# A change to a kernel

A Trainium2 kernel in raw Bass. Each change is traced through the code before it is run; then its result is given, and at the end why.

## The inputs

From the reference program:

~~~python
D_MODEL = 1024
BATCH = 1
SEQ = 256
DEPTH = 2
HEAD_DIM = 64
MOBA_HEADS = 8
MOBA_BLOCK = 256
MOBA_TOPK = 3
MOBA_Q_CHUNK = 32
SSM_D_INNER = D_MODEL
SSM_HEADDIM = 64
SSM_HEADS = SSM_D_INNER // SSM_HEADDIM
SSM_GROUPS = 4
SSM_STATE = 128
SSM_CONV = 4
SSM_CHUNK = 128
DT_MIN = 0.001
DT_MAX = 0.1
A_INIT_MAX = 16.0
DIL_HEADS = D_MODEL // HEAD_DIM
DIL_BRANCHES = ((128, 1), (512, 4), (2048, 16))
DIL_BLOCK = 128
REL_BUCKETS = 32
REL_MAX_DIST = 2048
REL_HEADS = max(MOBA_HEADS, DIL_HEADS)
FFN_DENSE = 2816
N_EXPERTS = 8
MOE_TOPK = 2
FFN_EXPERT = 3584
DEEPNORM_ALPHA = (2.0 * DEPTH) ** 0.25
DEEPNORM_BETA = (8.0 * DEPTH) ** -0.25
LN_EPS = 1e-5
RMS_EPS = 1e-5
N_EVEN = (DEPTH + 1) // 2
N_ODD = DEPTH // 2
MOBA_W = MOBA_HEADS * HEAD_DIM
SSM_BC = SSM_GROUPS * SSM_STATE
SSM_XBC = SSM_D_INNER + 2 * SSM_BC
EVEN_SPLITS = (MOBA_W, 2 * MOBA_W, 3 * MOBA_W, 3 * MOBA_W + SSM_D_INNER, 3 * MOBA_W + SSM_D_INNER + SSM_XBC)
EVEN_MIX = MOBA_W + SSM_D_INNER
~~~

The reference program's inputs, by name, type and shape:

~~~text
x: float32 [1, 256, 1024]
rel_bias: float32 [32, 16]
ln_mix_g: float32 [2, 1024]
ln_mix_b: float32 [2, 1024]
ln_ffn_g: float32 [2, 1024]
ln_ffn_b: float32 [2, 1024]
even_w_in: float32 [1, 1024, 4624]
even_conv_w: float32 [1, 4, 2048]
even_conv_b: float32 [1, 2048]
even_dt_bias: float32 [1, 16]
even_A_log: float32 [1, 16]
even_D: float32 [1, 16]
even_norm_g: float32 [1, 1024]
even_w_out: float32 [1, 1536, 1024]
ffn_w_in: float32 [1, 1024, 5632]
ffn_w_down: float32 [1, 2816, 1024]
odd_w_qkv: float32 [1, 1024, 3072]
odd_w_out: float32 [1, 1024, 1024]
moe_router: float32 [1, 1024, 8]
moe_w_in: float32 [1, 8, 1024, 7168]
moe_w_down: float32 [1, 8, 3584, 1024]
~~~

## The kernel

This version passes the check below. Parts that the changes do not touch are left out, as marked.

~~~python
import math
from contextlib import ExitStack, contextmanager
import numpy as np
import concourse.bass as bass
from concourse import mybir
F32 = mybir.dt.float32
F32R = mybir.dt.float32r
BF16 = mybir.dt.bfloat16
ALU = mybir.AluOpType
ACT = mybir.ActivationFunctionType
AX_X = mybir.AxisListType.X
P = 128
SEQ = 256
D = 1024
TT = SEQ // P
KC = D // P
HD = 64
EH = 8
OH = 16
SH = 16
SG = 4
CONV = 4
XBC_T = 16
FFN = 2816
NE = 8
FE = 3584
BUCKETS = 32
ALPHA = (2.0 * 2) ** 0.25
EPS = 1e-5
QSCALE = HD ** -0.5
MASKED = -1.0e30
RAW = 6
CUT = 3
UNIT = 2048
FFN_STEPS = FFN // 256
FE_STEPS = FE // 512
ROUNDS = SEQ // P
C_ID, C_UP, C_ONE, C_SU, C_JROW, C_REV, C_IDX, C_IDX8 = 0, 128, 256, 384, 512, 640, 768, 776
C_W = 784
# ... lines 40 to 62 left out
class Tally:
    def __init__(self, n=0):
        self.n = n
        self.loops = []
    def at(self, back=0):
        v = self.n - back
        for i, k in self.loops:
            v = i * k + v
        return v
    def up(self, k=1):
        self.n += k
        return self.at()
    def started(self, back=0):
        return bool(self.loops) or self.n - back > 0
@contextmanager
def rounds(eng, count, steps):
    first = {t: t.n for t in steps}
    with eng.Fori(0, count) as i:
        for t, k in steps.items():
            t.loops.append((i, k))
        yield i
    for t, k in steps.items():
        assert t.n - first[t] == k, (t.n - first[t], k)
        t.n = first[t] + k * count
        t.loops.pop()
def trunk(nc, x, rel_bias, ln_mix_g, ln_mix_b, ln_ffn_g, ln_ffn_b, even_w_in, even_conv_w,
# ... lines 89 to 91 left out
    with ExitStack() as ctx:
        def sb(name, shape, dt=F32):
            return ctx.enter_context(nc.sbuf_tensor(name, shape, dt))
        def sem(name):
            return ctx.enter_context(nc.semaphore(name))
# ... lines 97 to 104 left out
        con = sb("con", [P, C_W])
        zt = sb("zt", [P, 512], BF16)
        arena = sb("arena", [P, 17200])
        rel33 = sb("rel33", [BUCKETS + 1, OH])
# ... lines 109 to 123 left out
        l1 = sb("l1", [P, 8, TT])
        rot = sb("rot", [P, NE, 4])
        rtm = sb("rtm", [P, NE, 4])
        cj = sb("cj", [P, 1])
        def area(at, n, **kw):
            return arena[:, at:at + n]
        ident = con[:, C_ID:C_ID + P]
        upper = con[:, C_UP:C_UP + P]
# ... lines 132 to 136 left out
        PADW = SEQ + CONV - 1
# ... lines 138 to 175 left out
        ps = ctx.enter_context(nc.psum_tensor("ps", [P, 8, 512], F32))
        table = nc.dram_tensor("bias_by_distance", [2, OH, 512], F32, kind="Internal").ap()
# ... lines 178 to 220 left out
        ln_sd = sem("ln_sd")
        x_new = sem("x_new")
        dve_seq = sem("dve_seq")
        h_ps = sem("h_ps")
# ... lines 225 to 229 left out
        rt_ps = sem("rt_ps")
        rt_dve = sem("rt_dve")
        rt_act = sem("rt_act")
        pm_sb = sem("pm_sb")
# ... lines 234 to 237 left out
        pmT_sb = sem("pmT_sb")
        down_ps = sem("down_ps")
        yh = sem("yh")
        yl = sem("yl")
        sc_ps = sem("sc_ps")
        sc_add = sem("sc_add")
        zeroed = sem("zeroed")
        done = sem("done")
        EVEN = [("v", 1024), ("z", 1536), ("z", 2048), ("k", 512), ("q", 0),
                ("x", 2560), ("x", 3072), ("x", 3584), ("x", 4096)]
        ODD = [("k", 1024), ("k", 1536), ("q", 0), ("q", 512), ("v", 2048), ("v", 2560)]
        PIECES = {"v": 2, "z": 2, "k": 2, "q": 4, "x": 2}
        pieces = [PIECES[k] for k, _ in EVEN + ODD]
        pieces_by = [sum(pieces[:n + 1]) for n in range(len(pieces))]
        TRANSPOSED = "kqx"
        def groups(heads):
            return ([(0, list(range(h, h + 4))) for h in range(0, heads, 4)]
                    + [(1, list(range(h, h + 2))) for h in range(0, heads, 2)])
        TR_BANKS = [[4, 5, 6, 7], [4, 5, 6, 7, 4, 5], [4, 5, 6, 7], [4, 5, 6, 7], [0, 1, 2, 3], [0, 1, 2, 3]]
        TR_BEFORE = [sum(len(b) for b in TR_BANKS[:n]) for n in range(7)]
        OUT_BANKS = [0, 0, 4]
        block = ctx.enter_context(nc.Block())
        @block.sync
        def _(sp):
            unit = Tally()
            def load(src, chunks):
                slot = unit.n % RAW
                if unit.started(RAW - 1) and (unit.loops or unit.n >= RAW):
                    sp.wait_ge(lo_done, unit.at(RAW - 1))
                dst = raw[:, slot, :].rearrange("p (k n) -> p k n", k=chunks)
                sp.dma_start(dst, src).then_inc(raw_in[slot], 16)
                unit.up()
# ... lines 270 to 278 left out
            def ffn_in(c):
                load(f_in[:, :, bass.ds(c, 256)], KC)
                load(f_in[:, :, bass.ds(c + FFN, 256)], KC)
# ... lines 282 to 296 left out
            def up_block(e, c):
                for half in range(2):
                    load(e_in[:, bass.ds(e, 1), 4 * half:4 * half + 4, bass.ds(c, 512)]
                         .rearrange("p e k n -> p (e k) n"), 4)
            def down_block(e, k):
                for half in range(2):
                    load(e_dn[:, bass.ds(e, 1), bass.ds(k + 2 * half, 2), :]
                         .rearrange("p e k n -> p (e k) n"), 2)
            with rounds(sp, ROUNDS, {unit: 42 * NE}):
                with rounds(sp, NE, {unit: 42}) as e:
# ... lines 307 to 312 left out
                    down_block(e, 4 * (FE_STEPS - 1))
            sp.wait_ge(x_new, 4 * TT)
            sp.dma_start(out[0].rearrange("(t p) c -> p t c", p=P), xn[:, :, :]).then_inc(done, 16)
            sp.wait_ge(done, 16)
        @block.gpsimd
        def _(pool):
            def everywhere(src, n):
                return bass.AP(src.tensor, src.offset, [[0, P], [1, n]])
# ... lines 321 to 332 left out
            pool.memset(xp, 0.0).then_inc(set_up, 1)
            pool.memset(zt[:, :], 0.0).then_inc(set_up, 1)
            pool.wait_ge(tab_sb, 2)
            pool.dma_start(table.rearrange("l h s -> h l s"), tbs).then_inc(tab_out, 16)
# ... lines 337 to 347 left out
            for n, (g, b) in enumerate(((ln_ffn_g[0], ln_ffn_b[0]), (ln_mix_g[1], ln_mix_b[1]), (ln_ffn_g[1], ln_ffn_b[1]))):
                pool.wait_ge(x_new, TT * (n + 1))
                pool.dma_start(gb[:, 0, :], everywhere(g, D)).then_inc(par_in, 16)
                pool.dma_start(gb[:, 1, :], everywhere(b, D)).then_inc(par_in, 16)
        @block.scalar
        def _(act):
            unit = Tally()
            def hi():
                n = unit.n
                turn = 16 * (n // RAW + 1)
                for i, k in unit.loops:
                    turn = i * (16 * k // RAW) + turn
                act.wait_ge(raw_in[n % RAW], turn)
                if unit.loops or n >= CUT:
                    act.wait_ge(w_used, unit.at(CUT - 1))
                act.activation(w_hi[:, n % CUT, :], raw[:, n % RAW, :], ACT.Copy).then_inc(hi_done, 1)
                unit.up()
            def transposed_hi(n):
                dst = mT_hi if len(TR_BANKS[n]) == 6 else xT_hi
                for j, b in enumerate(TR_BANKS[n]):
                    act.wait_ge(tr_ps, TR_BEFORE[n] + j + 1)
                    act.activation(dst[:, 2 * j:2 * j + 2, :].rearrange("p c s -> p (c s)"), ps[:, b, :], ACT.Copy).then_inc(tr_hi, 1)
            def project_evac(n):
# ... lines 371 to 373 left out
                for b in range(2):
# ... lines 375 to 377 left out
                    elif kind == "v":
                        at = c0 - (1024 if even else 2048)
                        act.activation((v_e if even else v_o)[:, b, at:at + 512], src, ACT.Copy).then_inc(proj_sb, 1)
                    elif kind == "k":
                        at = (c0 - (512 if even else 1024)) // P + 2 * b
                        act.activation((kT_e if even else kT_o)[:, at:at + 2, :], src.rearrange("p (c s) -> p c s", c=2), ACT.Copy).then_inc(proj_sb, 1)
                    elif kind == "x":
                        at = (c0 - 2560) // P + 2 * b
                        act.activation(xp[:, at:at + 2, CONV - 1:], src.rearrange("p (c s) -> p c s", c=2), ACT.Copy).then_inc(proj_sb, 1)
                    else:
                        if b == 0:
# ... lines 389 to 394 left out
            def silu_conv(j):
                act.wait_ge(conv_raw, j + 1)
                act.activation(cv[:, 4 * j:4 * j + 4, :], cv[:, 4 * j:4 * j + 4, :], ACT.Silu).then_inc(conv_act, 1)
            p_count = Tally()
            def attention(heads, work, first):
                p = work[:, 0:1024].rearrange("p (b s) -> p b s", b=2)
                for g, (t, hs) in enumerate(groups(heads)):
                    act.wait_ge(neg_max, first + g + 1)
                    if g >= 2:
                        act.wait_ge(pT_ps, first + g - 1)
                    w = 512 // len(hs)
                    for m, h in enumerate(hs):
                        act.activation(p[:, g % 2, m * w:(m + 1) * w], ps[:, g % 2, m * w:(m + 1) * w], ACT.Exp,
                                       bias=rneg[:, g % 2, m:m + 1], scale=QSCALE,
                                       accum_out=rsum[:, t, h:h + 1]).then_inc(p_sb, 1)
            def norm_root(n):
                act.wait_ge(ln_var, n + 1)
                act.activation(rstd[:, :, 1], rstd[:, :, 0], ACT.Sqrt).then_inc(ln_sd, 1)
            transposed_hi(0)
            for n, (kind, _) in enumerate(EVEN):
                hi()
                hi()
                if n >= 1:
                    if n == 6:
                        act.wait_ge(set_up, 4)
                    project_evac(n - 1)
                if n >= 8:
                    silu_conv(n - 8)
            project_evac(len(EVEN) - 1)
            for j in range(1, 4):
                silu_conv(j)
            act.wait_ge(dt_dve, 1)
            act.activation(dts[:, 2, :], dts[:, 1, :], ACT.Exp).then_inc(dt_act, 1)
            act.activation(hpar[:, 1, :], hpar[:, 1, :], ACT.Exp).then_inc(dt_act, 1)
            act.wait_ge(dt_dve, 2)
            act.activation(dts[:, 4, :], dts[:, 3, :], ACT.Ln).then_inc(dt_act, 1)
            attention(EH, work_e, 0)
            for _ in range(CUT):
                hi()
            for b in range(4):
                act.wait_ge(xs_ps, b + 1)
                act.activation(xs[:, b // 2, 512 * (b % 2):512 * (b % 2) + 512], ps[:, b, :], ACT.Copy).then_inc(xs_sb, 1)
            for h in range(SH):
                act.wait_ge(seg_sb, 2 * h + 2)
                if h >= 2:
                    act.wait_ge(y_ps, h - 1)
                act.activation(decay[:, h % 2, :], tmpd[:, h % 2, :], ACT.Exp).then_inc(dec_sb, 1)
            act.wait_ge(dt_dve, 5)
            act.activation(gss[:, 1, :], gss[:, 0, :], ACT.Sqrt).then_inc(dt_act, 1)
            transposed_hi(1)
            for _ in range(3):
                hi()
            norm_root(0)
            hi()
            transposed_hi(2)
            h_c, a_c, t_c = Tally(), Tally(), Tally()
            def ffn_silu():
                act.wait_ge(h_ps, h_c.up())
                if a_c.started():
                    act.wait_ge(a_dve, a_c.at())
                a_c.up()
                act.activation(s_sb, ps[:, 4, :], ACT.Silu).then_inc(s_act, 1)
            def ffn_hi(first=False):
                act.wait_ge(a_dve, a_c.at())
                if not first:
                    act.wait_ge(w_used, unit.at(1))
                act.activation(aT_hi[:, :], a_sb, ACT.Copy).then_inc(aT_h, 1)
            def turned():
                act.wait_ge(aT_ps, t_c.up())
                act.activation(aT_hi[:, :], ps[:, 2, :], ACT.Copy).then_inc(aT_h, 1)
            hi()
            ffn_silu()
            hi()
            ffn_hi(first=True)
            with rounds(act, (FFN_STEPS - 1) // 2, {unit: 6, h_c: 2, a_c: 2}):
                for _ in range(2):
                    hi()
                    hi()
                    ffn_silu()
                    hi()
                    ffn_hi()
            norm_root(1)
            hi()
            hi()
            transposed_hi(3)
            for n in range(len(ODD)):
                if n:
                    hi()
                    hi()
                    project_evac(len(EVEN) + n - 1)
            project_evac(len(EVEN) + len(ODD) - 1)
            attention(OH, work_o, len(groups(EH)))
            for _ in range(2):
                hi()
            transposed_hi(4)
            hi()
            hi()
            norm_root(2)
            transposed_hi(5)
            act.wait_ge(rt_dve, 1)
            act.activation(l1[:, 5, :], l1[:, 4, :], ACT.Exp).then_inc(rt_act, 1)
            ga_c, yd_c = Tally(), Tally()
            def gathered():
                for b in range(2):
                    act.wait_ge(ga_ps, ga_c.up())
                    act.activation(xg_hi[:, 4 * b:4 * b + 4, :].rearrange("p c j -> p (c j)"), ps[:, 6 + b, :], ACT.Copy).then_inc(xg_h, 1)
            def out_parts():
                act.wait_ge(down_ps, yd_c.at())
                yd_c.up()
                for b in range(2):
                    act.activation(y_hi[:, 512 * b:512 * b + 512], ps[:, 4 + b, :], ACT.Copy, scale=cj[:, 0:1]).then_inc(yh, 1)
            def silu():
                act.wait_ge(h_ps, h_c.up())
                act.wait_ge(a_dve, a_c.at())
                a_c.up()
                h_c.up()
                act.activation(s_sb, ps[:, 0, :], ACT.Silu).then_inc(s_act, 1)
            act.wait_ge(zeroed, 3)
            gathered()
            with rounds(act, NE * ROUNDS, {unit: 42, h_c: 2 * FE_STEPS, a_c: FE_STEPS, t_c: FE_STEPS, ga_c: 2, yd_c: 1}):
                hi()
                hi()
                out_parts()
                hi()
                hi()
                silu()
                hi()
                hi()
                turned()
                with rounds(act, FE_STEPS - 1, {unit: 6, h_c: 2, a_c: 1, t_c: 1}):
                    hi()
                    hi()
                    silu()
                    for _ in range(4):
                        hi()
                    turned()
                gathered()
            out_parts()
            norm_root(3)
        @block.vector
        def _(dve):
            unit = Tally()
            own = Tally()
            def mine(ins):
                ins.then_inc(dve_seq, 1)
                own.up()
            def settle():
                dve.wait_ge(dve_seq, own.at())
            def lo():
                n = unit.n
                unit.up()
                dve.wait_ge(hi_done, unit.at())
                dve.tensor_tensor(w_lo[:, n % CUT, :], raw[:, n % RAW, :], w_hi[:, n % CUT, :].bitcast(F32), ALU.subtract).then_inc(lo_done, 1)
            def transposed_lo(n):
                hi_t, lo_t = (mT_hi, mT_lo) if len(TR_BANKS[n]) == 6 else (xT_hi, xT_lo)
                for j, b in enumerate(TR_BANKS[n]):
                    dve.wait_ge(tr_hi, TR_BEFORE[n] + j + 1)
                    dve.tensor_tensor(lo_t[:, 2 * j:2 * j + 2, :].rearrange("p c s -> p (c s)"), ps[:, b, :],
                                      hi_t[:, 2 * j:2 * j + 2, :].rearrange("p c s -> p (c s)").bitcast(F32),
                                      ALU.subtract).then_inc(tr_lo, 1)
            def conv(j):
                dve.wait_ge(proj_sb, pieces_by[5 + j])
                for c in range(4 * j, 4 * j + 4):
                    mine(dve.tensor_scalar(cv[:, c, :], xp[:, c, 0:SEQ], pcol[:, c:c + 1], pcol[:, 64 + c:65 + c], ALU.mult, ALU.add))
                for k in range(1, CONV):
                    settle()
                    for c in range(4 * j, 4 * j + 4):
                        ins = dve.scalar_tensor_tensor(out=cv[:, c, :], in0=xp[:, c, k:k + SEQ], scalar=pcol[:, 16 * k + c:16 * k + c + 1],
                                                       in1=cv[:, c, :], op0=ALU.mult, op1=ALU.add)
                        if k == CONV - 1 and c == 4 * j + 3:
                            ins.then_inc(conv_raw, 1)
                        else:
                            mine(ins)
            def attention(heads, work, first, banks):
                pT = work[:, 1024:2048].rearrange("p (b s) -> p b s", b=2)
                gs = groups(heads)
                def maxima(g):
                    t, hs = gs[g]
                    dve.wait_ge(s_ps, first + g + 1)
                    if g >= 2:
                        dve.wait_ge(p_sb, exps[g - 2])
                    mine(dve.tensor_reduce(rmx[:, g % 2, 0:len(hs)], ps[:, g % 2, :].rearrange("p (h s) -> p h s", h=len(hs)), AX_X, ALU.max))
                    settle()
                    dve.tensor_scalar(rneg[:, g % 2, 0:len(hs)], rmx[:, g % 2, 0:len(hs)], -QSCALE, None, ALU.mult).then_inc(neg_max, 1)
                def turned(g):
                    dve.wait_ge(pT_ps, first + g + 1)
                    if g >= 2:
                        dve.wait_ge(pv_ps, first + g - 1)
                    dve.tensor_copy(pT[:, g % 2, :], ps[:, 2 + g % 2, :]).then_inc(pT_sb, 1)
                base = 0 if heads == EH else EXPS_EVEN
                exps, n = [], base
                for t, hs in gs:
                    n += len(hs)
                    exps.append(n)
                maxima(0)
                for g in range(len(gs)):
                    if g + 1 < len(gs):
                        maxima(g + 1)
                    turned(g)
                dve.wait_ge(p_sb, exps[-1])
                mine(dve.reciprocal(rinv[:, :, 0:heads], rsum[:, :, 0:heads]))
                settle()
                dve.wait_ge(pv_ps, first + len(gs))
                mix = mix_e if heads == EH else mix_o
                for t in range(TT):
                    for half in range(heads // 8):
                        dve.tensor_tensor(mix[:, t, 512 * half:512 * half + 512].rearrange("p (h c) -> p h c", h=8),
                                          ps[:, banks + t * (heads // 8) + half, :].rearrange("p (h c) -> p h c", h=8),
                                          rinv[:, t, 8 * half:8 * half + 8].rearrange("p (h o) -> p h o", o=1).to_broadcast([P, 8, HD]),
                                          ALU.mult).then_inc(att_sb, 1)
            def layer_norm(n, parts):
                for t in range(TT):
                    for half in range(2):
# ... lines 608 to 629 left out
                for t in range(TT):
                    dve.tensor_tensor(xn[:, t, :], xn[:, t, :], gb[:, 1, :], ALU.add).then_inc(x_new, 1)
            EXPS_EVEN = sum(len(hs) for _, hs in groups(EH))
            dve.wait_ge(tab_ps, 1)
# ... lines 634 to 685 left out
            def per_head(a):
                return a.rearrange("p (h o) -> p h o", o=1).to_broadcast([P, SH, HD])
# ... lines 688 to 695 left out
            def differences(h):
                dve.wait_ge(seg_ps, h + 1)
                if h >= 2:
                    dve.wait_ge(dec_sb, h - 1)
                b = 4 + h % 2
                dve.tensor_scalar(tmpd[:, h % 2, 0:256], ps[:, b, 0:256], acs[:, 0, h:h + 1], 0.0, ALU.subtract, ALU.min).then_inc(seg_sb, 1)
                dve.tensor_scalar(tmpd[:, h % 2, 256:384], ps[:, b, 128:256], acs[:, 1, h:h + 1], 0.0, ALU.subtract, ALU.min).then_inc(seg_sb, 1)
            def masked_cb(g):
                dve.wait_ge(cb_ps, g + 1)
                if g >= 2:
                    dve.wait_ge(m_sb, 4 * g - 4)
                b = 6 + g % 2
                dve.tensor_tensor(cbm[:, g % 2, 0:128], ps[:, b, 0:128], upper, ALU.mult).then_inc(cb_sb, 1)
                dve.tensor_copy(cbm[:, g % 2, 128:256], ps[:, b, 128:256]).then_inc(cb_sb, 1)
                dve.tensor_tensor(cbm[:, g % 2, 256:384], ps[:, b, 256:384], upper, ALU.mult).then_inc(cb_sb, 1)
# ... lines 711 to 739 left out
            for t in range(TT):
                y = mix_e[:, t, 512:1536].rearrange("p (g c) -> p g c", g=SG)
                mine(dve.tensor_tensor(y, y, gss[:, 2, SG * t:SG * t + SG].rearrange("p (g o) -> p g o", o=1).to_broadcast([P, SG, gw]), ALU.mult))
            settle()
            dve.wait_ge(par_in, 16)
            mine(dve.tensor_tensor(mix_e[:, 0, 512:1536], mix_e[:, 0, 512:1536], normg, ALU.mult))
            mine(dve.tensor_tensor(mix_e[:, 1, 512:1536], mix_e[:, 1, 512:1536], normg, ALU.mult))
            settle()
            dve.tensor_copy(rtm[:, 0, :], rneg[:, 0, :]).then_inc(mix_sb, 1)
            transposed_lo(1)
            for _ in range(3):
                lo()
            dve.wait_ge(wout_ps, 1)
            layer_norm(0, lambda t, half: ps[:, OUT_BANKS[0] + 2 * t + half, :])
            lo()
            transposed_lo(2)
            h_c, s_c, t_c = Tally(), Tally(), Tally()
            def ffn_gate():
                dve.wait_ge(s_act, s_c.up())
                dve.wait_ge(h_ps, h_c.up())
                dve.tensor_tensor(a_sb, s_sb, ps[:, 5, :], ALU.mult).then_inc(a_dve, 1)
            def act_lo(src):
                dve.wait_ge(aT_h, t_c.up())
                dve.tensor_tensor(aT_lo[:, :], src, aT_hi[:, :].bitcast(F32), ALU.subtract).then_inc(aT_l, 1)
            lo()
            ffn_gate()
            lo()
            act_lo(a_sb)
            with rounds(dve, (FFN_STEPS - 1) // 2, {unit: 6, s_c: 2, h_c: 2, t_c: 2}):
                for _ in range(2):
                    lo()
                    lo()
                    ffn_gate()
                    lo()
                    act_lo(a_sb)
            dve.wait_ge(wout_ps, 2)
            layer_norm(1, lambda t, half: ps[:, OUT_BANKS[1] + 2 * t + half, :])
            lo()
            lo()
            transposed_lo(3)
            for n in range(1, len(ODD)):
                lo()
                lo()
            attention(OH, work_o, len(groups(EH)), 4)
            for _ in range(2):
                lo()
            transposed_lo(4)
            lo()
            lo()
            dve.wait_ge(wout_ps, 3)
            layer_norm(2, lambda t, half: ps[:, OUT_BANKS[2] + 2 * t + half, :])
            transposed_lo(5)
            idx = con[:, C_IDX:C_IDX + NE].rearrange("p (o e) -> p o e", o=1).to_broadcast([P, TT, NE])
            idx8 = con[:, C_IDX8:C_IDX8 + NE].rearrange("p (o e) -> p o e", o=1).to_broadcast([P, TT, NE])
            def L(n):
                return lg[:, n, :].rearrange("p (t e) -> p t e", t=TT)
            def wide(n):
                return l1[:, n, :].rearrange("p (t o) -> p t o", o=1).to_broadcast([P, TT, NE])
            dve.wait_ge(rt_ps, 1)
            mine(dve.tensor_copy(lg[:, 0, :], ps[:, 4, 0:TT * NE]))
            settle()
            for k in range(2):
                mine(dve.tensor_reduce(l1[:, k, :], L(k), AX_X, ALU.max))
                settle()
                mine(dve.tensor_tensor(L(4), L(k), wide(k), ALU.is_equal))
                settle()
                mine(dve.scalar_tensor_tensor(out=L(5), in0=L(4), scalar=-float(NE), in1=idx8, op0=ALU.mult, op1=ALU.add))
                settle()
                mine(dve.tensor_reduce(l1[:, 2 + k, :], L(5), AX_X, ALU.min))
                settle()
                mine(dve.tensor_tensor(L(2 + k), idx, wide(2 + k), ALU.is_equal))
                settle()
                if k == 0:
                    mine(dve.scalar_tensor_tensor(out=L(1), in0=L(2), scalar=-3.0e38, in1=L(0), op0=ALU.mult, op1=ALU.add))
                    settle()
            dve.tensor_tensor(l1[:, 4, :], l1[:, 1, :], l1[:, 0, :], ALU.subtract).then_inc(rt_dve, 1)
            mine(dve.tensor_tensor(L(6), L(2), L(3), ALU.add))
            settle()
            dve.tensor_copy(L(7), L(6)).then_inc(rt_dve, 1)
            dve.wait_ge(rt_act, 1)
            mine(dve.tensor_scalar(l1[:, 6, :], l1[:, 5, :], 1.0, None, ALU.add))
            settle()
            mine(dve.reciprocal(l1[:, 7, :], l1[:, 6, :]))
            settle()
            mine(dve.tensor_tensor(l1[:, 6, :], l1[:, 7, :], l1[:, 5, :], ALU.mult))
            settle()
            mine(dve.tensor_tensor(L(8), L(2), wide(7), ALU.mult))
            mine(dve.tensor_tensor(L(9), L(3), wide(6), ALU.mult))
            settle()
            mine(dve.tensor_tensor(rot[:, :, 2:4].rearrange("p e t -> p t e"), L(8), L(9), ALU.add))
            dve.wait_ge(rt_ps, 2)
            mine(dve.scalar_tensor_tensor(out=lg[:, 1, :], in0=ps[:, 5, 0:TT * NE], scalar=1000.0, in1=lg[:, 7, :], op0=ALU.add, op1=ALU.mult))
            settle()
            mine(dve.tensor_scalar(rot[:, :, 0:2].rearrange("p e t -> p t e"), L(1), 1000.0, None, ALU.subtract))
            settle()
            def select():
                for t in range(TT):
                    dve.tensor_scalar(Pm[:, t, :], jrow, rot[:, 0, t:t + 1], None, ALU.is_equal).then_inc(pm_sb, 1)
            def turn_round():
                mine(dve.tensor_copy(rtm[:, 0:NE - 1, :], rot[:, 1:NE, :]))
                mine(dve.tensor_scalar(rtm[:, NE - 1, 0:2], rot[:, 0, 0:2], float(P), None, ALU.subtract))
                mine(dve.tensor_copy(rtm[:, NE - 1, 2:4], rot[:, 0, 2:4]))
                settle()
                mine(dve.tensor_copy(rot[:, :, :], rtm[:, :, :]))
                settle()
            ga_c, y_c, sc_c, mt_c, sa_c = Tally(), Tally(), Tally(), Tally(), Tally()
            def gathered():
                for b in range(2):
                    dve.wait_ge(xg_h, ga_c.up())
                    dve.tensor_tensor(xg_lo[:, 4 * b:4 * b + 4, :].rearrange("p c j -> p (c j)"), ps[:, 6 + b, :],
                                      xg_hi[:, 4 * b:4 * b + 4, :].rearrange("p c j -> p (c j)").bitcast(F32), ALU.subtract).then_inc(xg_l, 1)
            def out_parts():
                dve.wait_ge(yh, y_c.up(2))
                for b in range(2):
                    dve.scalar_tensor_tensor(out=y_lo[:, 512 * b:512 * b + 512], in0=ps[:, 4 + b, :], scalar=cj[:, 0:1],
                                             in1=y_hi[:, 512 * b:512 * b + 512].bitcast(F32), op0=ALU.mult, op1=ALU.subtract).then_inc(yl, 1)
            def add_back():
                for t in range(TT):
                    for half in range(2):
                        dve.wait_ge(sc_ps, sc_c.up())
                        a = acc[:, t, 512 * half:512 * half + 512]
                        dve.tensor_tensor(a, a, ps[:, SC_BANKS[2 * t + half], :], ALU.add).then_inc(sc_add, 1)
            def gate():
                dve.wait_ge(s_act, s_c.up())
                dve.wait_ge(h_ps, h_c.up(2))
                dve.tensor_tensor(a_sb, s_sb, ps[:, 1, :], ALU.mult).then_inc(a_dve, 1)
            dve.memset(ps[:, 4:6, :], 0.0).then_inc(zeroed, 1)
            dve.memset(cj[:, :], 0.0).then_inc(zeroed, 1)
            dve.memset(PmT.bitcast(F32), 0.0).then_inc(zeroed, 1)
            mine(dve.memset(acc, 0.0))
            settle()
            select()
            gathered()
            with rounds(dve, NE * ROUNDS, {unit: 42, s_c: FE_STEPS, h_c: 2 * FE_STEPS, t_c: FE_STEPS, ga_c: 2, y_c: 2, sc_c: 4, mt_c: 1, own: 5 - 1 + 0}):
                lo()
                lo()
                out_parts()
                lo()
                lo()
                lo()
                gate()
                lo()
                add_back()
                act_lo(ps[:, 2, :])
                dve.wait_ge(pmT_ps, mt_c.up())
                dve.tensor_copy(PmT, ps[:, 3, 0:SEQ]).then_inc(pmT_sb, 1)
                dve.tensor_copy(cj[:, :], ps[:, 3, SEQ:SEQ + 1]).then_inc(pmT_sb, 1)
                turn_round()
                select()
                with rounds(dve, FE_STEPS - 1, {unit: 6, s_c: 1, h_c: 2, t_c: 1}):
                    lo()
                    lo()
                    lo()
                    gate()
                    lo()
                    lo()
                    lo()
                    act_lo(ps[:, 2, :])
                gathered()
            dve.wait_ge(pmT_sb, 2 * NE * ROUNDS)
            out_parts()
            add_back()
            dve.wait_ge(sc_add, 4 * (NE * ROUNDS + 1))
            layer_norm(3, lambda t, half: acc[:, t, 512 * half:512 * half + 512])
        @block.tensor
        def _(pe):
            unit = Tally()
            def arrive():
                slot = unit.n % CUT
                unit.up()
                pe.wait_ge(lo_done, unit.at())
                return slot
            def mm(o, a, b, start=False):
                return pe.matmul(o, a, b, start=start, stop=True, skip_group_check=True)
            def mm3(o, a_hi, a_lo, b_hi, b_lo, start=False):
                mm(o, a_hi, b_hi, start)
                mm(o, a_hi, b_lo)
                return mm(o, a_lo, b_hi)
            def turn_parts(n, src):
                for j, b in enumerate(TR_BANKS[n]):
                    if j >= 4:
                        pe.wait_ge(tr_lo, TR_BEFORE[n] + j - 3)
                    for c in range(2):
                        for t in range(TT):
                            col = (2 * j + c) * P
                            ins = pe.transpose(ps[:, b, c * SEQ + t * P:c * SEQ + t * P + P], src[:, t, col:col + P], ident)
                    ins.then_inc(tr_ps, 1)
            def project(n):
                kind = (EVEN + ODD)[n][0]
                if n >= 2:
                    pe.wait_ge(proj_sb, pieces_by[n - 2])
                b0 = 2 * (n % 2)
                for half in range(2):
                    slot = arrive()
                    w = [a[:, slot, :].rearrange("p (k n) -> p k n", k=4) for a in (w_hi, w_lo)]
                    for j in range(4 if kind in TRANSPOSED else 2):
                        for k in range(4):
                            kc = 4 * half + k
                            if kind in TRANSPOSED:
                                o = ps[:, b0 + j // 2, (j % 2) * SEQ:(j % 2) * SEQ + SEQ]
                                cols = slice(j * P, j * P + P)
                                ins = mm3(o, w[0][:, k, cols], w[1][:, k, cols], xT_hi[:, kc, :], xT_lo[:, kc, :],
                                          start=(kc == 0 and j % 2 == 0))
                            else:
                                toks = slice(j * P, j * P + P)
                                ins = mm3(ps[:, b0 + j, :], xT_hi[:, kc, toks], xT_lo[:, kc, toks], w[0][:, k, :], w[1][:, k, :], start=(kc == 0))
                    ins.then_inc(w_used, 1)
                mm(ps[:, b0, 0:2], zt[:, 0:P], zt[:, 0:2]).then_inc(proj_ps, 1)
            def attention(heads, first, work, banks):
                F = F_e if heads == EH else F_o
                q = qz_e if heads == EH else qz_o
                k = kT_e if heads == EH else kT_o
                v = v_e if heads == EH else v_o
                p = work[:, 0:1024].rearrange("p (b s) -> p b s", b=2)
                pT = work[:, 1024:2048].rearrange("p (b s) -> p b s", b=2)
                gs = groups(heads)
                exps, n = [], 0 if heads == EH else sum(len(hs) for _, hs in groups(EH))
                for t, hs in gs:
                    n += len(hs)
                    exps.append(n)
                def logits(g):
                    t, hs = gs[g]
                    if g >= 2:
                        pe.wait_ge(p_sb, exps[g - 2])
                    w = 512 // len(hs)
                    o = ps[:, g % 2, :]
                    mm(o.rearrange("p (h s) -> p h s", h=len(hs)), rev, F[:, hs[0]:hs[0] + len(hs), SEQ - w:SEQ], start=True)
                    for m, h in enumerate(hs):
                        ins = mm(o[:, m * w:(m + 1) * w], q[:, h, t * P:t * P + P], k[:, h // 2, 0:w])
                    ins.then_inc(s_ps, 1)
                def turn(g):
                    pe.wait_ge(p_sb, exps[g])
                    if g >= 2:
                        pe.wait_ge(pT_sb, first + g - 1)
                    for j in range(4):
                        ins = pe.transpose(ps[:, 2 + g % 2, j * P:j * P + P], p[:, g % 2, j * P:j * P + P], ident)
                    ins.then_inc(pT_ps, 1)
                def values(g):
                    t, hs = gs[g]
                    pe.wait_ge(pT_sb, first + g + 1)
                    for m, h in enumerate(hs):
                        b = banks + t * (heads // 8) + h // 8
                        for kc in range(t + 1):
                            j = m * (t + 1) + kc
                            ins = mm(ps[:, b, (h % 8) * HD:(h % 8) * HD + HD], pT[:, g % 2, j * P:j * P + P],
                                     v[:, kc, h * HD:h * HD + HD], start=(h % 8 == 0 and kc == 0))
                    ins.then_inc(pv_ps, 1)
# ... lines 987 to 994 left out
            def project_out(n, chunks, banks):
                for _ in range(chunks // 2):
# ... lines 997 to 1007 left out
                    ins.then_inc(w_used, 1)
                mm(ps[:, banks, 0:2], zt[:, 0:P], zt[:, 0:2]).then_inc(wout_ps, 1)
            pe.wait_ge(con_in, 160)
            for l in range(2):
                mm(ps[0:OH, l, :], rel33[:, :], hot[:, l, :], start=True)
            pe.transpose(ps[:, 2, 0:80], crow, ident[0:80, 0:80]).then_inc(tab_ps, 1)
            turn_parts(0, xn)
# ... lines 1015 to 1025 left out
            pe.wait_ge(dt_dve, 3)
            mm(ps[:, 5, 0:SH], upper, dts[:, 1, 0:SH], start=True)
            mm(ps[:, 5, SH:2 * SH], ones, dts[:, 1, 0:SH])
            mm(ps[:, 5, SH:2 * SH], upper, dts[:, 1, SH:2 * SH]).then_inc(acs_ps, 1)
# ... lines 1030 to 1040 left out
            def sums(h):
                if h >= 2:
                    pe.wait_ge(seg_sb, 2 * h - 2)
                b = 4 + h % 2
                mm(ps[:, b, 0:256], dts[:, 1, h:h + 1].to_broadcast([P, P]), upper_ones, start=True)
                mm(ps[:, b, 128:256], dts[:, 1, SH + h:SH + h + 1].to_broadcast([P, P]), upper).then_inc(seg_ps, 1)
            def group_cb(g):
                if g >= 2:
                    pe.wait_ge(cb_sb, 3 * (g - 1))
                B, C = cv[:, 8 + g, :], cv[:, 12 + g, :]
                mm(ps[:, 6 + g % 2, 0:256], B[:, 0:P], C, start=True)
                mm(ps[:, 6 + g % 2, 256:384], B[:, P:SEQ], C[:, P:SEQ]).then_inc(cb_ps, 1)
            group_cb(0)
            sums(0)
            sums(1)
            for h in range(SH):
# ... lines 1057 to 1063 left out
                M = decay[:, h % 2, :]
# ... lines 1065 to 1074 left out
            project_out(0, 12, 0)
            pe.wait_ge(x_new, TT)
            turn_parts(2, xn)
            s_c, t_c, a_c = Tally(), Tally(), Tally()
            for b in range(4):
                mm(ps[:, b, :], zt[:, 0:P], zt[:, :], start=True)
            pe.wait_ge(tr_lo, TR_BEFORE[3])
            def ffn_up():
                if a_c.started():
                    pe.wait_ge(a_dve, a_c.at())
                a_c.up()
                for bank in (4, 5):
# ... lines 1087 to 1093 left out
                    ins.then_inc(w_used, 1)
                mm(ps[:, 4, 0:2], zt[:, 0:P], zt[:, 0:2]).then_inc(h_ps, 1)
            def ffn_down():
                pe.wait_ge(aT_l, t_c.up())
                slot = arrive()
                w = [a[:, slot, :].rearrange("p (k n) -> p k n", k=2) for a in (w_hi, w_lo)]
                for k in range(2):
                    for t in range(TT):
                        toks = slice(k * SEQ + t * P, k * SEQ + t * P + P)
                        for half in range(2):
                            cols = slice(512 * half, 512 * half + 512)
                            ins = mm3(ps[:, 2 * t + half, :], aT_hi[:, toks], aT_lo[:, toks], w[0][:, k, cols], w[1][:, k, cols])
                ins.then_inc(w_used, 1)
            ffn_up()
            with rounds(pe, (FFN_STEPS - 1) // 2, {unit: 6, t_c: 2, a_c: 2}):
                for _ in range(2):
                    ffn_up()
                    ffn_down()
            ffn_down()
            mm(ps[:, 0, 0:2], zt[:, 0:P], zt[:, 0:2]).then_inc(wout_ps, 1)
            pe.wait_ge(x_new, 2 * TT)
            turn_parts(3, xn)
            pe.wait_ge(tr_lo, TR_BEFORE[4])
            for n in range(len(EVEN), len(EVEN) + len(ODD)):
                project(n)
            pe.wait_ge(proj_sb, pieces_by[-1])
            pe.wait_ge(F_in, 32)
            attention(OH, len(groups(EH)), work_o, 4)
            pe.wait_ge(att_sb, 2 + 4)
            turn_parts(4, mix_o)
            pe.wait_ge(tr_lo, TR_BEFORE[5])
            project_out.kc = 0
            project_out(2, 8, 4)
            pe.wait_ge(x_new, 3 * TT)
            turn_parts(5, xn)
            pe.wait_ge(tr_lo, TR_BEFORE[6])
            pe.wait_ge(con_in, 176)
            for t in range(TT):
                for kc in range(KC):
                    for part in (xT_hi, xT_lo):
                        ins = mm(ps[:, 4, t * NE:t * NE + NE], part[:, kc, t * P:t * P + P].bitcast(F32), rout[:, kc, :],
                                 start=(t == 0 and kc == 0 and part is xT_hi))
            ins.then_inc(rt_ps, 1)
            pe.wait_ge(rt_dve, 2)
            mm(ps[:, 5, 0:NE], strict, lg[:, 7, 0:NE], start=True)
            mm(ps[:, 5, NE:2 * NE], ones, lg[:, 7, 0:NE])
            mm(ps[:, 5, NE:2 * NE], strict, lg[:, 7, NE:2 * NE]).then_inc(rt_ps, 1)
            pm_c, xg_c, y_c, pt_c, sa_c, se_c = Tally(), Tally(), Tally(), Tally(), Tally(), Tally()
            def gather():
                pe.wait_ge(pm_sb, pm_c.up(2))
                for b in range(2):
                    for c in range(4):
                        kc = 4 * b + c
                        for t in range(TT):
                            ins = mm(ps[:, 6 + b, c * P:c * P + P], xn[:, t, kc * P:kc * P + P], Pm[:, t, :], start=(t == 0))
                    ins.then_inc(ga_ps, 1)
            def up(bank):
                for half in range(2):
                    slot = arrive()
                    w = [a[:, slot, :].rearrange("p (k n) -> p k n", k=4) for a in (w_hi, w_lo)]
                    for k in range(4):
                        kc = 4 * half + k
                        ins = mm3(ps[:, bank, :], xg_hi[:, kc, :], xg_lo[:, kc, :], w[0][:, k, :], w[1][:, k, :], start=(kc == 0))
                    ins.then_inc(w_used, 1)
                mm(ps[:, bank, 0:2], zt[:, 0:P], zt[:, 0:2]).then_inc(h_ps, 1)
            def turn():
                pe.wait_ge(a_dve, a_c.at())
                for c in range(4):
                    ins = pe.transpose(ps[:, 2, c * P:c * P + P], a_sb[:, c * P:c * P + P], ident)
                ins.then_inc(aT_ps, 1)
            def down():
                pe.wait_ge(aT_l, t_c.up())
                for u in range(2):
                    slot = arrive()
                    w = [a[:, slot, :].rearrange("p (k n) -> p k n", k=2) for a in (w_hi, w_lo)]
                    for k in range(2):
                        rows = slice((2 * u + k) * P, (2 * u + k) * P + P)
                        for half in range(2):
                            cols = slice(512 * half, 512 * half + 512)
                            ins = mm3(ps[:, 4 + half, :], aT_hi[:, rows], aT_lo[:, rows], w[0][:, k, cols], w[1][:, k, cols])
                    ins.then_inc(w_used, 1)
            def scatter():
                pe.wait_ge(yl, y_c.up(2))
                for t in range(TT):
                    for half in range(2):
                        n = 2 * t + half
                        if n == 3:
                            pe.wait_ge(sc_add, sa_c.at() + 1)
                        cols = slice(512 * half, 512 * half + 512)
                        mm(ps[:, SC_BANKS[n], :], PmT[:, t * P:t * P + P], y_hi[:, cols], start=True)
                        mm(ps[:, SC_BANKS[n], :], PmT[:, t * P:t * P + P], y_lo[:, cols]).then_inc(sc_ps, 1)
                sa_c.up(4)
            def gate_up():
                pe.wait_ge(a_dve, a_c.at())
                a_c.up()
                up(0)
                up(1)
            gather()
            with rounds(pe, NE * ROUNDS, {unit: 42, pm_c: 2, xg_c: 2, y_c: 2, sa_c: 4, t_c: FE_STEPS, a_c: FE_STEPS, pt_c: 2}):
                pe.wait_ge(xg_l, xg_c.up(2))
                gate_up()
                scatter()
                for b in range(2):
                    mm(ps[:, 4 + b, :], zt[:, 0:P], zt[:, :], start=True)
                turn()
                pe.wait_ge(sc_add, sa_c.at())
                for t in range(TT):
                    pe.transpose(ps[:, 3, t * P:t * P + P], Pm[:, t, :], ident)
                for t in range(TT):
                    ins = mm(ps[:, 3, SEQ:SEQ + 1], Pm[:, t, :], rot[:, 0, 2 + t:3 + t], start=(t == 0))
                ins.then_inc(pmT_ps, 1)
                with rounds(pe, FE_STEPS - 1, {unit: 6, t_c: 1, a_c: 1}):
                    gate_up()
                    down()
                    turn()
                pe.wait_ge(pmT_sb, pt_c.up(2))
                gather()
                down()
                mm(ps[:, 4, 0:2], zt[:, 0:P], zt[:, 0:2]).then_inc(down_ps, 1)
            scatter()
SC_BANKS = [6, 7, 3, 6]
_INS = ["x", "rel_bias", "ln_mix_g", "ln_mix_b", "ln_ffn_g", "ln_ffn_b", "even_w_in", "even_conv_w",
        "even_conv_b", "even_dt_bias", "even_A_log", "even_D", "even_norm_g", "even_w_out",
        "ffn_w_in", "ffn_w_down", "odd_w_qkv", "odd_w_out", "moe_router", "moe_w_in", "moe_w_down"]
_OUTS = [((1, SEQ, D), "float32")]
def kernel(**inputs):
    import numpy as _np
    import concourse.bacc as _bacc
    from concourse import mybir as _mybir
    from concourse.bass_utils import run_bass_kernel_spmd as _run
    nc = _bacc.Bacc("TRN2", target_bir_lowering=False, num_devices=1)
    arrays, args = {}, []
    named = [(n, _np.ascontiguousarray(inputs[n])) for n in _INS]
    named += list(zip(("const", "hot"), shape_constants()))
    for name, a in named:
        arrays[f"in_{name}_dram"] = a
        args.append(nc.dram_tensor(f"in_{name}_dram", a.shape, _mybir.dt.from_np(a.dtype), kind="ExternalInput").ap())
    for i, (shape, dtype) in enumerate(_OUTS):
        args.append(nc.dram_tensor(f"out_{i}_dram", shape, _mybir.dt.from_np(_np.dtype(dtype)), kind="ExternalOutput").ap())
    trunk(nc, *args)
    r = _run(nc, [arrays], core_ids=[0])
    return r.results[0]["out_0_dram"]
~~~

## The check

Each version is built for the chip and then run in the instruction-level simulator with its race detector on. The run must end, and the outputs must be finite and agree with the reference within bounds. A version can fail by a data race, a semaphore race, a deadlock, NaN or inf, wrong values, a read of memory that it has not written, or a refusal by the build. The simulator fills memory that was never written with NaN and refuses most reads of bytes that still belong to an earlier tile.

## Change 1, to the kernel above

~~~diff
--- before.py
+++ after.py
@@ -499,8 +499,7 @@
                     act.wait_ge(ga_ps, ga_c.up())
                     act.activation(xg_hi[:, 4 * b:4 * b + 4, :].rearrange("p c j -> p (c j)"), ps[:, 6 + b, :], ACT.Copy).then_inc(xg_h, 1)
             def out_parts():
-                act.wait_ge(down_ps, yd_c.at())
-                yd_c.up()
+                act.wait_ge(down_ps, yd_c.up())
                 for b in range(2):
                     act.activation(y_hi[:, 512 * b:512 * b + 512], ps[:, 4 + b, :], ACT.Copy, scale=cj[:, 0:1]).then_inc(yh, 1)
             def silu():
@@ -509,7 +508,7 @@
                 a_c.up()
                 h_c.up()
                 act.activation(s_sb, ps[:, 0, :], ACT.Silu).then_inc(s_act, 1)
-            act.wait_ge(zeroed, 3)
+            act.wait_ge(zeroed, 2)
             gathered()
             with rounds(act, NE * ROUNDS, {unit: 42, h_c: 2 * FE_STEPS, a_c: FE_STEPS, t_c: FE_STEPS, ga_c: 2, yd_c: 1}):
                 hi()
@@ -832,6 +831,8 @@
             settle()
             mine(dve.tensor_scalar(rot[:, :, 0:2].rearrange("p e t -> p t e"), L(1), 1000.0, None, ALU.subtract))
             settle()
+            dve.tensor_copy(rtm[:, 0, 0:2], rot[:, 0, 0:2]).then_inc(rt_dve, 1)
+            dve.wait_ge(rt_dve, 3)
             def select():
                 for t in range(TT):
                     dve.tensor_scalar(Pm[:, t, :], jrow, rot[:, 0, t:t + 1], None, ALU.is_equal).then_inc(pm_sb, 1)
@@ -863,7 +864,6 @@
                 dve.wait_ge(s_act, s_c.up())
                 dve.wait_ge(h_ps, h_c.up(2))
                 dve.tensor_tensor(a_sb, s_sb, ps[:, 1, :], ALU.mult).then_inc(a_dve, 1)
-            dve.memset(ps[:, 4:6, :], 0.0).then_inc(zeroed, 1)
             dve.memset(cj[:, :], 0.0).then_inc(zeroed, 1)
             dve.memset(PmT.bitcast(F32), 0.0).then_inc(zeroed, 1)
             mine(dve.memset(acc, 0.0))
@@ -1188,6 +1188,10 @@
                 a_c.up()
                 up(0)
                 up(1)
+            mm(ps[:, 4, :], zt[:, 0:P], zt[:, :], start=True)
+            pe.wait_ge(x_new, 3 * TT)
+            mm(ps[:, 5, :], zt[:, 0:P], zt[:, :], start=True).then_inc(down_ps, 1)
+            pe.wait_ge(rt_dve, 3)
             gather()
             with rounds(pe, NE * ROUNDS, {unit: 42, pm_c: 2, xg_c: 2, y_c: 2, sa_c: 4, t_c: FE_STEPS, a_c: FE_STEPS, pt_c: 2}):
                 pe.wait_ge(xg_l, xg_c.up(2))
~~~

### Trace

1. Hunks in order.
 - Scalar `out_parts`: the wait on `down_ps` goes from `yd_c.at()` to `yd_c.up()`.
 - Scalar prologue: `zeroed` threshold 3 becomes 2.
 - Vector: an added copy `rtm[:, 0, 0:2]` from `rot[:, 0, 0:2]` raises `rt_dve`, then waits for 3.
 - Vector: the memset of `ps[:, 4:6, :]` is removed.
 - Tensor: two zero matmuls into banks 4 and 5, with waits on `x_new` and `rt_dve` around them; the second raises `down_ps`.

2. `down_ps` counts. Formerly trip i waited for i, and the tail for 16 (NE * ROUNDS = 8 * 2 = 16). Now trip 0 waits for 1, trip 7 for 8, trip 15 for 16, and the tail for 17. The increments are one from the new bank 5 matmul and one at each trip's end, so 1 + i before trip i and 17 at the tail. `yd_c` still moves by 1 per trip, so the assertion in `rounds` holds. The counts match.

3. `zeroed` counts. The remaining increments are the memsets of `cj` and `PmT`, two in all, and the Scalar wait asks for 2. The removed memset's other consumer was Scalar's read of banks 4 and 5 in the first `out_parts`, which is now behind `down_ps` >= 1. The increment sits on the bank 5 matmul; bank 4's matmul is earlier on the same queue, and the Trainium skill's TensorE page states that matmuls complete in program order. Vector's `out_parts` follows through `yh`. Closed.

4. Vector copy. `rot[:, :, 0:2]` is written by a `mine` instruction followed by `settle()`, so its bytes have landed. `rtm[:, 0, :]` was written long before with `mix_sb`, on the same engine. `rt_dve` had two increments, `l1[:, 4, :]` and `L(7)`; the copy makes 3, and only Vector raises it. Existing waits for 1 and 2 remain met by the first two. Does Vector wait on itself for ever? The copy precedes the wait, needs nothing further, and so completes. `turn_round` later rewrites `rtm` after that wait. No fault here.

5. Operands of the new matmuls. `zt` is [P, 512] BF16, so `zt[:, 0:P]` by `zt[:, :]` gives 128 x 512 fp32, exactly one bank. The loop body already issues the same form. `zt` was zeroed by Pool under `set_up`, and the Tensor queue has used it through every projection. Legal and written.

6. Bank 4: who last touched it? The router logits go to `ps[:, 4, t * NE:t * NE + NE]` and raise `rt_ps` to 1. Vector reads them by `mine(dve.tensor_copy(lg[:, 0, :], ps[:, 4, 0:TT * NE]))` and settles before the `rt_dve` increments. Tensor executes `pe.wait_ge(rt_dve, 2)` before the bank 5 counts, hence before the new bank 4 matmul. The read is finished by then.

7. Bank 5: who last touched it? Tensor writes `ps[:, 5, 0:NE]` and `ps[:, 5, NE:2 * NE]` and raises `rt_ps` to 2. Vector then reads it in `in0=ps[:, 5, 0:TT * NE], scalar=1000.0`, after `dve.wait_ge(rt_ps, 2)`. What holds the new write `mm(ps[:, 5, :], ..., start=True)` until that read is over? Ahead of it stand the bank 4 matmul and `pe.wait_ge(x_new, 3 * TT)`, that is 6. Tensor already waited for 6 before `turn_parts(5, xn)`, so this wait passes at once and concerns `layer_norm(2)`, not the count read.

8. The one semaphore that follows the read is `rt_dve` at 3: read, settle, write of `rot`, settle, copy. Its wait, `pe.wait_ge(rt_dve, 3)`, comes after the bank 5 matmul and guards only `gather()`. So after the count matmuls raise `rt_ps` to 2, Tensor runs on through one 512-column matmul and overwrites bank 5. Meanwhile Vector, after `rt_dve` 2, still has `rt_act`, reciprocal and several settled operations before it reaches the bank 5 read. The write is likely to land first, and no semaphore orders the pair either way. The former memset was on Vector itself, after the read and its settle.

9. Consequence by the PSUM page: two engines on one bank and quadrant at once collide, and an early overwrite gives counts of zero and wrong slots in `rot`. The unordered pair itself exists on every schedule.

10. Remaining places: trip 0 `scatter` waits for `yl` before banks 4 and 5 are zeroed again, so the new data are consumed first. `cj` and `PmT` are still zeroed before Scalar's wait.

11. Weighing: the counts of `down_ps`, `zeroed` and `rt_dve` agree, and bank 4 is ordered. The bank 5 write against Vector's read of the expert counts is unordered, which the race detector should report before wrong values are compared. A data race on PSUM bank 5 is forecast.

Verdict before the run: it fails with a data race (chance of passing: 3 in 100).

### Result

The version failed with a data race.

~~~text
PsumBankConflict: PSUM bank conflict (core 0): DVE READ(ps) and the earlier PE WRITE(ps) both use PSUM bank 5, partitions 0-31, and nothing orders them: the earlier instruction is PE instruction #3286 and engine DVE is only synchronized with PE instructions through #3284.
Prior Instruction I-4537 :  PE Matmult wait:S[x_new]>=6 out=[dt.float32@ps_set+2560:[[4096, 128], [1, 512]]] in=[dt.bfloat16@zt_set:[[512, 128], [1, 512]], dt.bfloat16@zt_set:[[512, 128], [1, 128]]] start_tensor_calc=True stop_tensor_calc=True tile_size=(128, 128) tile_position=(0, 0)  update:S[down_ps]++1
Current Instruction I-1787 : DVE TensorScalarPtr wait:S[rt_ps]>=2 out=[dt.float32@lg_set+16:[[160, 128], [1, 16]]] in=[dt.float32@ps_set+2560:[[4096, 128], [1, 16]], 1000, dt.float32@lg_set+112:[[160, 128], [1, 16]]] op0=AluOpType.add reverse0=False op1=AluOpType.mult reverse1=False apply_transpose=False is_tensor_scalar_addr=False is_scalar_tensor_tensor=True is_tensor_tensor_scan=False negate_second_output=False  update:S[dve_seq]++1
~~~

## Trying a fix

Steps 7 and 8 found it: PE #3286 is the bank 5 zero matmul, waiting only for `S[x_new]>=6`, while I-1787 is DVE's count read, synchronized through PE #3284. The repair puts the existing `rt_dve` wait for 3 before that matmul, replacing `x_new`.

~~~diff
--- before.py
+++ after.py
@@ -1190,7 +1190,6 @@
                 up(1)
             mm(ps[:, 4, :], zt[:, 0:P], zt[:, :], start=True)
-            pe.wait_ge(x_new, 3 * TT)
+            pe.wait_ge(rt_dve, 3)
             mm(ps[:, 5, :], zt[:, 0:P], zt[:, :], start=True).then_inc(down_ps, 1)
-            pe.wait_ge(rt_dve, 3)
             gather()
             with rounds(pe, NE * ROUNDS, {unit: 42, pm_c: 2, xg_c: 2, y_c: 2, sa_c: 4, t_c: FE_STEPS, a_c: FE_STEPS, pt_c: 2}):
~~~

The third `rt_dve` increment follows the bank 5 read and its settle, so the zero matmul is now ordered after the read. Vector needs only `rt_ps` 2 and `rt_act` 1 to get there, both raised earlier, so no deadlock arises. Tensor already waited for `x_new` 6. Counts stay at 17 for `down_ps` and 2 for `zeroed`. The remaining risk is a hidden fault in the first trip, which appears small. Chance of passing: 93 in 100.

The patched version passed the check.

The simulator's pass confirms the order on bank 5 and shows no second fault; it was not run on a chip. The patch cures the fault: the write now waits for the copy after the read. It drops the redundant `x_new` wait, and the move of the zeroing to Tensor stays. The forecast's "both raised earlier" is false for `rt_act`: Scalar raises it after `rt_dve` 1, with nothing ordering it before Tensor reaches its wait. There is still no deadlock, since Vector raises `rt_dve` to 1 without needing anything from Tensor's later queue.

## Why change 1 failed

The rule is the PSUM page's: accesses by two engines to one bank and quadrant need a semaphore between them. Before the change, Vector's own order and waits were enough: `dve.memset(ps[:, 4:6, :], 0.0)` stood behind the count read and its `settle()`. A run on a chip could go wrong (not tried): that page says such a meeting raises `PSUM_COLLISION`, and an earlier write leaves zeros for the counts.

The trace in hindsight. The forecast of failure was right, by the cause the message names; steps 7 and 8 decided it.

Step 8 is false in "The one semaphore that follows the read is `rt_dve` at 3": the read raises `dve_seq`, the `cj` and `PmT` memsets raise `zeroed`, and `select()` raises `pm_sb`. Tensor does wait on `pm_sb`, but in `gather()`, also after the write, so the finding stands.

Recounted and agreeing: `down_ps` 1 to 17, `zeroed` 2, `rt_dve` 3. The patched version's pass bears those counts and the operands out for the simulator only. It bears out step 6 as well, since the bank 4 matmul still stands above the `rt_dve` 3 wait and rests on the printed `pe.wait_ge(rt_dve, 2)`. Two points rest on left-out lines: that Tensor waits for Pool's memset of `zt` (step 5), and that nothing else raises `down_ps`, `zeroed` or `rt_dve` (steps 2 to 4).

To carry over. When a write to a PSUM bank moves to an engine other than the one that last read it, find a semaphore count that is reached only once that read is complete. Check that the writing engine waits for it, directly or through another engine, before the write. A count that can be reached before the read, or a wait placed after the write, does not order the two.
